# A change to a kernel

A Trainium2 kernel in Tile. Each change is traced through the code before it is run; then its result is given, and at the end why.

## The inputs

From the reference program:

~~~python
D_MODEL = 2048
BATCH = 1
SEQ = 256
DEPTH = 2
N_HEADS_MLA = 16
QK_NOPE_DIM = 128
QK_ROPE_DIM = 64
V_HEAD_DIM = 128
Q_LORA_RANK = 512
KV_LORA_RANK = 512
ROPE_THETA = 10000.0
Q_BLOCK = 128
LRU_WIDTH = D_MODEL
LRU_HEADS = 16
LRU_BLOCK = LRU_WIDTH // LRU_HEADS
CONV_WIDTH = 4
LRU_C = 8.0
D_FF = 4 * D_MODEL
PLE_DIM = 256
EPS = 1e-6
IN_SPLITS = (Q_LORA_RANK, KV_LORA_RANK + QK_ROPE_DIM, LRU_WIDTH, LRU_WIDTH, D_MODEL, D_MODEL)
D_IN = Q_LORA_RANK + KV_LORA_RANK + QK_ROPE_DIM + 2 * LRU_WIDTH + 2 * D_MODEL
kernel_name = 'hybrid_mla_rglru_gated_parallel'
_drawn_inputs = setup_inputs
def setup_inputs(seed: int = 0) -> dict:
    key = jax.random.key(seed)
    ks = jax.random.split(key, 26)
    f32 = jnp.float32
    def nrm(k, shape, fan_in):
        return jax.random.normal(k, shape, f32) * (fan_in ** -0.5)
    def gain(k, shape):
        return 1.0 + 0.02 * jax.random.normal(k, shape, f32)
    u = jax.random.uniform(ks[13], (DEPTH, LRU_WIDTH), f32, minval=0.9, maxval=0.999)
    a0 = u ** (1.0 / LRU_C)
    lru_lambda = jnp.log(a0) - jnp.log1p(-a0)
    return {
        'x': jax.random.normal(ks[0], (BATCH, SEQ, D_MODEL), f32),
        'p': jax.random.normal(ks[1], (DEPTH, BATCH, SEQ, PLE_DIM), f32),
        'positions': jnp.broadcast_to(jnp.arange(SEQ, dtype=jnp.int32)[None, :], (BATCH, SEQ)),
        'g_mix': gain(ks[2], (DEPTH, D_MODEL)),
        'w_in': nrm(ks[3], (DEPTH, D_MODEL, D_IN), D_MODEL),
        'g_q': gain(ks[4], (DEPTH, Q_LORA_RANK)),
        'w_qb': nrm(ks[5], (DEPTH, Q_LORA_RANK, N_HEADS_MLA * (QK_NOPE_DIM + QK_ROPE_DIM)), Q_LORA_RANK),
        'g_kv': gain(ks[6], (DEPTH, KV_LORA_RANK)),
        'w_kvb': nrm(ks[7], (DEPTH, KV_LORA_RANK, N_HEADS_MLA * (QK_NOPE_DIM + V_HEAD_DIM)), KV_LORA_RANK),
        'conv_w': nrm(ks[8], (DEPTH, CONV_WIDTH, LRU_WIDTH), CONV_WIDTH),
        'conv_b': 0.01 * jax.random.normal(ks[9], (DEPTH, LRU_WIDTH), f32),
        'w_a': nrm(ks[10], (DEPTH, LRU_HEADS, LRU_BLOCK, LRU_BLOCK), LRU_BLOCK),
        'b_a': 0.01 * jax.random.normal(ks[11], (DEPTH, LRU_WIDTH), f32),
        'w_x': nrm(ks[12], (DEPTH, LRU_HEADS, LRU_BLOCK, LRU_BLOCK), LRU_BLOCK),
        'b_x': 0.01 * jax.random.normal(ks[14], (DEPTH, LRU_WIDTH), f32),
        'lru_lambda': lru_lambda,
        'w_out': nrm(ks[15], (DEPTH, D_MODEL, D_MODEL), D_MODEL),
        'g_mlp': gain(ks[16], (DEPTH, D_MODEL)),
        'w_up': nrm(ks[17], (DEPTH, D_MODEL, D_FF), D_MODEL),
        'w_down': nrm(ks[18], (DEPTH, D_FF, D_MODEL), D_FF),
        'g_ple': gain(ks[19], (DEPTH, D_MODEL)),
        'w_ple_gate': nrm(ks[20], (DEPTH, D_MODEL, D_MODEL), D_MODEL),
        'w_ple_proj': nrm(ks[21], (DEPTH, PLE_DIM, D_MODEL), PLE_DIM),
        'g_final': gain(ks[22], (D_MODEL,)),
    }
def setup_inputs(seed=0):
    import zlib
    import numpy as np
    out = dict(_drawn_inputs(seed))
    spreads = {}
    factors = {'g_mix': 5.135,
     'g_q': 8.0,
     'g_kv': 8.0,
     'conv_b': 3.309,
     'b_a': 8.0,
     'b_x': 8.0,
     'g_ple': 8.0,
     'g_final': 2.817}
    for name, (base, spread) in spreads.items():
        noise = np.random.default_rng([zlib.crc32(name.encode()), seed]).standard_normal(out[name].shape)
        drawn = base * np.exp(spread * noise) if base else spread * noise
        out[name] = __import__('jax').numpy.asarray(drawn.astype(out[name].dtype))
    for name, factor in factors.items():
        out[name] = (out[name] * factor).astype(out[name].dtype)
    return out
~~~

## The kernel

This version passes the check below. Parts that the changes do not touch are left out, as marked.

~~~python
import math
from collections import deque
from contextlib import ExitStack, nullcontext
from fractions import Fraction
import concourse.bass as bass
import concourse.tile as tile
from concourse import mybir
from concourse._compat import with_exitstack
from concourse.masks import make_causal_mask, make_identity
F32 = mybir.dt.float32
F32R = mybir.dt.float32r
I32 = mybir.dt.int32
AF = mybir.ActivationFunctionType
ALU = mybir.AluOpType
PSUM = bass.MemoryType.PSUM
P = 128
S = 256
D = 2048
KT = D // P
DEPTH = 2
HEADS = 16
GROUPS = HEADS // 2
D_FF = 8192
CHUNKS = D_FF // D
EPS = 1e-6
ROPE_HALF = 32
THETA = 10000.0
SCALE = 192.0 ** -0.5
NEG = -1.0e30
GELU_C = math.sqrt(2.0 / math.pi)
ROUND = 12582912.0
PC = {}
# ... lines 33 to 39 left out
NPC = _c
HALVES_PER_LAYER = 2 * (4 + 4 + 1 + GROUPS * 10 + 16 + CHUNKS * 32 + 18)
_PI = Fraction(
# ... lines 43 to 58 left out
def _centered(x):
    x = x - math.floor(x)
    return x - 1 if x > Fraction(1, 2) else x
@with_exitstack
def trunk_kernel(ctx: ExitStack, tc: tile.TileContext, xT, pT, pos, par, gfin, invf, wu, out, cfg):
    nc = tc.nc
    const = ctx.enter_context(tc.tile_pool(name="const", bufs=1))
    wraw = ctx.enter_context(tc.tile_pool(name="wraw", bufs=cfg.get("raw", 5)))
    wsp = ctx.enter_context(tc.tile_pool(name="wsp", bufs=cfg.get("sp", 3)))
    tmp = ctx.enter_context(tc.tile_pool(name="tmp", bufs=cfg.get("tmp", 6)))
    att = ctx.enter_context(tc.tile_pool(name="att", bufs=1))
    tiny = ctx.enter_context(tc.tile_pool(name="tiny", bufs=4))
    banks = {
        t: (ctx.enter_context(tc.tile_pool(name=f"ps_{t}", bufs=n, space=PSUM)), n)
        for t, n in (("mm", 3), ("s", 2), ("t", 1), ("o", 1), ("r", 1))
    }
    V, A, T, G = nc.vector, nc.scalar, nc.tensor, nc.gpsimd
    def f(ap):
        return ap.bitcast(F32)
# ... lines 78 to 80 left out
    LA, PD = cfg.get("la", 2), cfg.get("pd", 7)
    def load(h):
        t = wraw.tile([P, 1024], F32, tag="raw", name=f"raw{h}")
        nc.sync.dma_start(out=t, in_=wu[h])
        raws[h] = t
    def load_to(h):
        while nxt["dma"] <= min(h, n_halves - 1):
            load(nxt["dma"])
            nxt["dma"] += 1
    E = {"P": 0.0, "V": 0.0, "A": 0.0, "G": 0.0}
    LATENCY = 0.12
    def split_half(h):
        load_to(h)
        src = raws.pop(h)
        hi = wsp.tile([P, 1024], F32R, tag="hi", name=f"hi{h}")
        lo = wsp.tile([P, 1024], F32R, tag="lo", name=f"lo{h}")
        A.activation(hi, src, AF.Copy)
        E["A"] = max(E["A"], E["P"]) + 0.95
        work(E["A"] + LATENCY - 0.3, E["A"])
        V.tensor_tensor(out=lo, in0=src, in1=f(hi), op=ALU.subtract)
        E["V"] = max(E["V"], E["A"] + LATENCY) + 1.14
        halves[h] = (hi, lo, E["V"] + LATENCY)
    jobs, done = [], {}
    WINDOW = cfg.get("window", 2600) / 1000.0
    STALL = cfg.get("stall", 1000) / 1000.0
    class Job:
        def __init__(self, keys, rank, deps, steps):
            self.keys, self.rank, self.deps, self.steps = keys, rank, deps, deque(steps)
            self.ready = E["P"]
        def start(self):
            if self.deps:
                if any(d not in done for d in self.deps):
                    return None
                self.ready = max([self.ready] + [done[d] for d in self.deps])
                self.deps = ()
            eng = self.steps[0][0]
            return max(E[eng], self.ready + LATENCY)
        def step(self, start):
            eng, cost, fn = self.steps.popleft()
            fn()
            E[eng] = self.ready = start + cost
            if not self.steps:
                jobs.remove(self)
                for k in self.keys:
                    done[k] = self.ready
        def force(self):
            for d in self.deps:
                for j in jobs:
                    if d in j.keys:
                        j.force()
                        break
            while self.steps:
                self.step(self.start())
    def later(key, *steps, deps=(), rank=1, also=()):
        job = Job((key, *also), rank, deps, steps)
        at = len(jobs)
        while at and jobs[at - 1].rank > rank:
            at -= 1
        jobs.insert(at, job)
    def need(key):
        if key not in done:
            next(j for j in jobs if key in j.keys).force()
        E["P"] = max(E["P"], done[key] + LATENCY)
    def work(until_v, until_a):
        until = {"V": until_v, "A": until_a, "G": until_v}
        while True:
            best = None
            for j in jobs:
                at = j.start()
                if at is None:
                    continue
                eng = j.steps[0][0]
                idle = at - E[eng]
                if at < until[eng] and (idle < 0.02 or at < E["P"] + STALL) and (best is None or idle < best[0] - 0.02):
# ... lines 155 to 160 left out
    def half():
        h = nxt["used"]
        nxt["used"] += 1
        while nxt["half"] <= min(h + min(LA, max(h - 1, 0)), n_halves - 1):
            split_half(nxt["half"])
            nxt["half"] += 1
        load_to(h + PD)
        EST.append((h, E['P'], E['V'], E['A']))
        work(E["P"] + WINDOW + 0.9, E["P"] + WINDOW)
        hi, lo, at = halves.pop(h)
        E["P"] = max(E["P"], at)
        return hi, lo
    def mm3(o, wh, wl, ah, al, start, stop):
        T.matmul(o, lhsT=wh, rhs=ah, start=start, stop=False)
        T.matmul(o, lhsT=wh, rhs=al, start=False, stop=False)
        T.matmul(o, lhsT=wl, rhs=ah, start=False, stop=stop)
        E["P"] += 0.328
# ... lines 178 to 191 left out
    def bank(tag, name, key):
        pool, bufs = banks[tag]
        last = readers.setdefault(tag, [])
        if len(last) >= bufs:
            need(last[-bufs])
        last.append(key)
        return pool.tile([P, 512], F32, tag=tag, name=name)
    def mm_bank(name, key):
        return bank("mm", name, key)
    def mm_tile(name, key, act):
        ps = mm_bank(name, key)
        for i in range(2):
            mm_half(ps, act, i)
        return ps
    def mm_tiles(name, act, hooks=(), crossed=False):
        ps = []
        for i in range(4):
            t, s = (i % 2, i // 2) if crossed else (i // 2, i % 2)
            if s == 0:
                ps.append(mm_bank(f"{name}_{t}", (name, t)))
            mm_half(ps[t], act, s)
            if s == 1:
                yield t, ps[t]
            if i < len(hooks) and hooks[i] is not None:
                hooks[i]()
    def plus(o, ps):
        d = {}
        def copy():
            d["o"] = o()
            A.activation(d["o"], ps[:, S:512], AF.Copy)
        def add():
            V.tensor_tensor(out=d["o"], in0=ps[:, 0:S], in1=d["o"], op=ALU.add)
        return ("A", 0.27, copy), ("V", 0.36, add)
    def mm_pair(name, act, to, hooks=(), crossed=False):
        d = {}
        def part(t):
            if t == 0:
                d["t"] = to()
            return d["t"][:, t * S:(t + 1) * S]
        for t, ps in mm_tiles(name, act, hooks, crossed):
            later((name, t), *plus(lambda t=t: part(t), ps), deps=((name, 0),) if t else (), rank=-1)
        return d, ((name, 0), (name, 1))
    def dup(r, n=2):
        return r.unsqueeze(1).to_broadcast([P, n, S])
    def wide(t):
        return t.rearrange("p (a s) -> p a s", s=S)
    def t512(name):
        return tmp.tile([P, 512], F32, tag="t", name=name)
    def t256(name):
        return tmp.tile([P, S], F32, tag="h", bufs=cfg.get("tmp2", 3), name=name)
    x = const.tile([P, KT, S], F32, name="x")
    bufA, bufB = (const.tile([P, KT, 2, S], F32R, name=n) for n in ("bufA", "bufB"))
    parT = const.tile([P, DEPTH * NPC], F32, name="parT")
    gf = const.tile([P, KT], F32, name="gf")
# ... lines 246 to 253 left out
    def param(l, n, i=0, w=1):
        c, _ = PC[n]
        c += l * NPC + i
        return parT[:, c:c + w]
    ident = const.tile([P, P], F32, name="ident")
    make_identity(nc, ident)
    ones = const.tile([P, P], F32, name="ones")
    V.memset(ones, 1.0)
    power = const.tile([P, 4], F32, name="power")
    G.memset(power, -0.5)
    mask = const.tile([P, S], F32, name="mask")
    V.memset(mask[:, 0:P], 0.0)
    make_causal_mask(nc, mask[:, P:S], NEG)
    perm = const.tile([P, P], F32, name="perm")
# ... lines 268 to 275 left out
    ropeC = const.tile([P, S], F32, name="ropeC")
    ropeS = const.tile([P, S], F32, name="ropeS")
    def rope_tables():
        fr = const.tile([P, 1], F32, name="invf")
        nc.sync.dma_start(out=fr, in_=invf)
        slots = []
        for n, tag in enumerate(("xch", "xcl", "vh", "vl")):
            w = att.tile([P, 512], F32, tag=tag, name=f"rope_w{n}")
# ... lines 284 to 287 left out
        def ts(*a, **kw):
            ops.append(("V", 0.21, lambda: V.tensor_scalar(*a, **kw)))
        def tt(*a, **kw):
            ops.append(("V", 0.35, lambda: V.tensor_tensor(*a, **kw)))
        def rounded(o, src, by):
            ts(out=o, in0=src, scalar1=by, scalar2=ROUND, op0=ALU.mult, op1=ALU.add)
            ts(out=o, in0=o, scalar1=ROUND, scalar2=None, op0=ALU.subtract)
        def less(o, src, kk, c):
            ops.append(("V", 0.35, lambda: V.scalar_tensor_tensor(out=o, in0=kk, scalar=-c, in1=src, op0=ALU.mult, op1=ALU.add)))
# ... lines 297 to 327 left out
        ops.append(("A", 1.0, lambda: A.activation(ropeC, k2, AF.Sin)))
        later("rope", *ops, rank=2)
    cl = const.tile([P, DEPTH, 16], F32, name="cl")
    cl2 = const.tile([P, DEPTH, 16], F32, name="cl2")
    hba = const.tile([P, DEPTH, 16], F32, name="hba")
    hbx = const.tile([P, DEPTH, 16], F32, name="hbx")
    def lru_constants():
        work_ = t512("lru_c")
        used = [0]
        def t():
            used[0] += 2 * 16
            return work_[:, used[0] - 32:used[0]].rearrange("p (l n) -> p l n", l=DEPTH)
        def both(n):
            c = PC[n][0]
            return parT.rearrange("p (l n) -> p l n", l=DEPTH)[:, :, c:c + 16]
# ... lines 343 to 345 left out
        def ts(out, in0, a, b=None, op0=ALU.mult, op1=ALU.add):
            kw = {} if b is None else {"op1": op1}
            ops.append(("V", 0.09, lambda: V.tensor_scalar(out=out, in0=in0, scalar1=a, scalar2=b, op0=op0, **kw)))
        def tt(out, in0, in1, op=ALU.mult):
            ops.append(("V", 0.1, lambda: V.tensor_tensor(out=out, in0=in0, in1=in1, op=op)))
# ... lines 351 to 367 left out
        ts(cl2, s2, -2.0)
        later("lru_c", *ops)
    class Norm:
        def __init__(self, name, n, parts=1, before=None):
            self.name, self.n, self.parts, self.before = name, n, parts, before
            self.acc, self.adds, self.extra = [None] * parts, [[] for _ in range(parts)], []
            self.tiles = {}
        def squares(self, key, src, i=0, deps=(), rank=1, last=False):
            self.adds[i].append(key)
            d = {}
            def square():
                if self.acc[i] is None:
                    d["sq"] = self.acc[i] = const.tile([P, 512], F32, tag="nacc", bufs=2, name=f"nacc_{self.name}_{i}")
                    d["first"] = True
                else:
                    d["sq"] = t512(f"sq_{self.name}")
                A.activation(d["sq"], src(), AF.Square)
            def add():
                if "first" not in d:
                    V.tensor_tensor(out=self.acc[i], in0=self.acc[i], in1=d["sq"], op=ALU.add)
            def fold():
                a = self.acc[i]
                V.tensor_tensor(out=a[:, 0:S], in0=a[:, 0:S], in1=a[:, S:512], op=ALU.add)
            later(key, ("A", 0.52, square), ("V", 0.6, add), deps=deps, rank=0 if last else rank)
            if last:
                later((self.name, "fold", i), ("V", 0.35, fold), deps=tuple(self.adds[i]), rank=0)
        def tile_squares(self, key, src, deps=(), rank=1):
            self.extra.append(key)
            def square():
                self.tiles[key] = t256(f"sq_{self.name}_{len(self.tiles)}")
                A.activation(self.tiles[key], src(), AF.Square)
            later(key, ("A", 0.3, square), deps=deps, rank=rank)
        def root(self, spread=True, where="r"):
            for i in range(self.parts):
                need((self.name, "fold", i))
            ms = bank(where, f"ms_{self.name}", (self.name, "y"))
            w = 2 * self.parts
            for i in range(self.parts):
                for j in range(2):
                    for n, key in enumerate([None] + self.extra):
                        if n:
                            need(key)
                        src = self.tiles[key] if n else self.acc[i]
                        T.matmul(
                            ms[:, 2 * i + j:2 * i + j + 1], lhsT=src[:, j * P:(j + 1) * P], rhs=ones[:, 0:1],
                            start=n == 0, stop=n == len(self.extra),
                        )
            E["P"] += 0.3 * w
            work = tiny.tile([P, 64], F32, tag="nt", bufs=2, name=f"nt_{self.name}")
            used = [0]
            def t():
                used[0] += w
                return work[:, used[0] - w:used[0]]
            v, y = t(), t()
            ops, src = [], ms[:, 0:w]
            def by_parts(o):
                return o.rearrange("p (n j) -> p n j", j=2)
            if self.before is not None:
                need((self.before.name, "y"))
                b, b2 = self.before.y, t()
                bb, bb2 = (o[:, 0:2].unsqueeze(1).to_broadcast([P, self.parts, 2]) for o in (b, b2))
                ops.append(("V", 0.07, lambda: V.tensor_tensor(out=b2[:, 0:2], in0=b, in1=b, op=ALU.mult)))
                ops.append(("V", 0.07, lambda: V.tensor_tensor(out=by_parts(v), in0=by_parts(ms[:, 0:w]), in1=bb2, op=ALU.mult)))
                src = v
            ops += [
                ("V", 0.07, lambda: V.tensor_scalar(out=v, in0=src, scalar1=1.0 / self.n, scalar2=EPS, op0=ALU.mult, op1=ALU.add)),
                ("G", 0.3 + 0.15 * w, lambda: G.tensor_tensor(out=y, in0=v, in1=power[:, 0:w], op=ALU.pow)),
            ]
            if self.before is not None:
                ops.append(("V", 0.07, lambda: V.tensor_tensor(out=by_parts(y), in0=by_parts(y), in1=bb, op=ALU.mult)))
            self.y = y
            def diagonals():
                self.dg = t512(f"dg_{self.name}")
                for i in range(w):
                    V.tensor_scalar(
                        out=self.dg[:, i * P:(i + 1) * P], in0=ident, scalar1=self.y[:, i:i + 1], scalar2=None, op0=ALU.mult,
                    )
            later((self.name, "y"), *ops, rank=-1)
            if spread:
                later((self.name, "dg"), ("V", 0.15 * w, diagonals), deps=((self.name, "y"),), rank=-1)
        def spread(self):
            need((self.name, "dg"))
            rb = bank("o", f"rb_{self.name}", (self.name, "R"))
            w = 2 * self.parts * P
            T.matmul(rb[:, 0:w], lhsT=ones, rhs=self.dg[:, 0:w], start=True, stop=True)
            E["P"] += 0.9 if w > S else 0.45
            def copy():
                if self.parts == 1:
                    self.R = const.tile([P, S], F32, tag="R", name=f"R_{self.name}")
                else:
                    self.R = t512(f"R_{self.name}")
                A.activation(self.R, rb[:, 0:w], AF.Copy)
            later((self.name, "R"), ("A", 0.3, copy), rank=0)
        def factor(self):
            return ((self.name, "R"),)
    def pair_of(buf, p):
        return buf[:, 2 * p:2 * p + 2, :].rearrange("p a s -> p (a s)")
    def parts(buf, p):
        return tuple(buf[:, 2 * p:2 * p + 2, w, :] for w in range(2))
    def x_split(pair, dst, l, gname, deps=(), rank=1):
        ts = [(param(l, gname, t), x[:, t, :], dst[0][:, t, 0, :], dst[0][:, t, 1, :]) for t in (2 * pair, 2 * pair + 1)]
        def high(t):
            g, src, h, lo = ts[t]
            A.activation(h, src, AF.Copy, scale=g)
        def low(t):
            g, src, h, lo = ts[t]
            V.scalar_tensor_tensor(out=lo, in0=src, scalar=g, in1=f(h), op0=ALU.mult, op1=ALU.subtract)
        for t in range(2):
            later((dst[1], 2 * pair + t), ("A", 0.4, lambda t=t: high(t)), ("V", 0.4, lambda t=t: low(t)), deps=deps[t:t + 1] if len(deps) > 1 else deps, rank=rank)
    PT = tuple(att.tile([P, 512], F32R, name=f"pt_{w}") for w in ("hi", "lo"))
    for w in PT:
        V.memset(f(w[:, 0:P]), 0.0)
    xbuf = att.tile([P, 2, 260], F32, name="xbuf")
    V.memset(xbuf[:, :, 0:4], 0.0)
    def split_steps(d, name, src, tag, cols=512):
        def high():
            d["src"] = src()
            for w in "hl":
                d[w] = att.tile([P, cols], F32R, name=f"{name}{w}", tag=f"{tag}{w}")
            A.activation(d["h"], d["src"], AF.Copy)
        def low():
            V.tensor_tensor(out=d["l"], in0=d["src"], in1=f(d["h"]), op=ALU.subtract)
        return ("A", 0.5 if cols > S else 0.3, high), ("V", 0.6 if cols > S else 0.35, low)
    def rotated(name, y, tag, where="r"):
        sw = bank(where, f"sw_{name}", ("rot", name))
        T.matmul(sw[:, 0:S], lhsT=perm, rhs=y, start=True, stop=True)
        d = {}
        def turn():
            t1, t2 = t256(f"t1_{name}"), t256(f"t2_{name}")
            V.tensor_tensor(out=t1, in0=y, in1=ropeC, op=ALU.mult)
            V.tensor_tensor(out=t2, in0=sw[:, 0:S], in1=ropeS, op=ALU.mult)
            V.tensor_tensor(out=t1, in0=t1, in1=t2, op=ALU.add)
            d["t"] = t1
        later(("rot", name), ("V", 1.1, turn), *split_steps(d, f"{tag}{name}", lambda: d["t"], tag, S), rank=0)
        return d
    BOUNDARY = {0: lambda n: (None, None, None, n.root), 1: lambda n: (None, None, n.spread)}
    def mixer(l, u, mg, norm):
        nl = Norm(f"c{l}", 512, 2, norm)
        raw, cn, late = {}, {}, []
        def dest(i, pr):
            raw[i, pr] = att.tile([P, 512], F32, tag="qk"[i] + "hl"[pr], name=f"raw{i}{pr}_{l}")
            return raw[i, pr]
        hooks = {1: (norm.root, None, None, norm.spread)} if l else {2: (None, norm.root), 3: (norm.spread,)}
        for n in range(4):
            i, pr = divmod(n, 2)
            _, keys = mm_pair(f"c{i}{pr}_{l}", u, lambda i=i, pr=pr: dest(i, pr), hooks.get(n, ()), n == 0)
            if l == n == 0:
                rope_tables()
                lru_constants()
            nl.squares((nl.name, "sq", n), lambda i=i, pr=pr: raw[i, pr], i, deps=keys, last=pr == 1)
        kr = {}
        ps_k = mm_tile(f"kr_{l}", ("kr1", l), u)
        def evac_kr():
            kr["y"] = att.tile([P, S], F32, tag="oT", name=f"ykr_{l}")
            return kr["y"]
        later(("kr1", l), *plus(evac_kr, ps_k), rank=0)
        later(
            ("kr", l), ("V", 0.35, lambda: V.tensor_tensor(out=kr["y"], in0=kr["y"], in1=norm.R, op=ALU.mult)),
            deps=norm.factor() + (("kr1", l),), rank=0,
        )
        nl.root()
        def normed():
            def steps(i, pr):
                d = {}
                def scale():
                    if pr == 0:
                        cn[i] = tuple(att.tile([P, 4, S], F32R, name=f"c{i}{w}_{l}", tag=f"c{i}{w}") for w in ("hi", "lo"))
                    d["v"] = t512(f"cn{i}{pr}_{l}")
                    for t in range(2):
                        V.scalar_tensor_tensor(
                            out=d["v"][:, t * S:(t + 1) * S], in0=raw[i, pr][:, t * S:(t + 1) * S],
                            scalar=param(l, ("g_q", "g_kv")[i], 2 * pr + t), in1=nl.R[:, i * S:(i + 1) * S],
                            op0=ALU.mult, op1=ALU.mult,
                        )
                def high():
                    A.activation(pair_of(cn[i][0], pr), d["v"], AF.Copy)
                def low():
                    V.tensor_tensor(out=pair_of(cn[i][1], pr), in0=d["v"], in1=f(pair_of(cn[i][0], pr)), op=ALU.subtract)
                return ("V", 0.8, scale), ("A", 0.52, high), ("V", 0.6, low)
            for i in (1, 0):
                for pr in range(2):
                    later(("cn", l, i, pr), *steps(i, pr), deps=nl.factor() + ((("cn", l, i, 0),) if pr else ()), rank=0)
        def rot_kr():
            need("rope")
            need(("kr", l))
            kr["rot"] = rotated(f"k{l}", kr["y"], "kr", "o")
        def spread():
            nl.spread()
            normed()
        for g in range(GROUPS):
            group(l, g, u, mg, norm, cn, kr, (
                (None, None, None, spread) if g == 0 else (),
                rot_kr if g == 0 else None,
            ))
    def group(l, g, u, mg, norm, cn, kr, hooks):
        nm = f"{l}_{g}"
        h0 = 2 * g
        t_ = {}
        d_x, k_x = mm_pair(f"xb_{nm}", u, lambda: t512(f"xb_{nm}"), hooks[0])
        def xb():
            V.tensor_tensor(out=xbuf[:, :, 4:260], in0=wide(d_x["t"]), in1=dup(norm.R), op=ALU.mult)
        def conv_first():
            t_["xc"] = att.tile([P, 512], F32, tag="xc", name=f"xc_{nm}")
            for t in range(2):
                A.activation(
                    t_["xc"][:, t * S:(t + 1) * S], xbuf[:, t, 4:260], AF.Identity,
                    bias=param(l, "conv_b", h0 + t), scale=param(l, "conv_w", 48 + h0 + t),
                )
        def conv(j):
            for t in range(2):
                c = t_["xc"][:, t * S:(t + 1) * S]
                V.scalar_tensor_tensor(
                    out=c, in0=xbuf[:, t, j + 1:j + 257], scalar=param(l, "conv_w", 16 * j + h0 + t), in1=c, op0=ALU.mult, op1=ALU.add,
                )
        d_xc = t_["xcs"] = {}
        later(("xb", nm), ("V", 0.6, xb), deps=norm.factor() + k_x + ((("xc", f"{l}_{g - 1}"),) if g else ()), rank=0)
        later(
            ("xc", nm), ("A", 0.8, conv_first), ("V", 0.8, lambda: conv(2)), ("V", 0.8, lambda: conv(1)), ("V", 0.8, lambda: conv(0)),
            *split_steps(d_xc, f"xc{nm}", lambda: t_["xc"], "xc"),
            deps=(("xb", nm),) + ((("rec", f"{l}_{g - 1}"),) if g else ()),
        )
        d_y, k_y = mm_pair(f"yb_{nm}", u, lambda: t512(f"yb_{nm}"))
        def y_evac():
            t_["y"] = att.tile([P, 512], F32, tag="gel", name=f"y_{nm}")
            V.tensor_tensor(out=wide(t_["y"]), in0=wide(d_y["t"]), in1=dup(norm.R), op=ALU.mult)
        def y_square():
            t_["y2"] = t512(f"y2_{nm}")
            A.activation(t_["y2"], t_["y"], AF.Square)
        def y_cube():
            y2 = t_["y2"]
            V.tensor_scalar(out=y2, in0=y2, scalar1=0.044715, scalar2=1.0, op0=ALU.mult, op1=ALU.add)
            V.tensor_tensor(out=y2, in0=y2, in1=t_["y"], op=ALU.mult)
        def y_tanh():
            A.activation(t_["y2"], t_["y2"], AF.Tanh, scale=GELU_C)
        def y_gelu():
            V.scalar_tensor_tensor(out=t_["y"], in0=t_["y2"], scalar=1.0, in1=t_["y"], op0=ALU.add, op1=ALU.mult)
        later(("yb", nm), ("V", 0.6, y_evac), deps=norm.factor() + k_y + ((("rec", f"{l}_{g - 1}"),) if g else ()), rank=0)
        later(
            ("gelu", nm), ("A", 0.52, y_square), ("V", 1.05, y_cube), ("A", 0.52, y_tanh), ("V", 0.6, y_gelu),
            deps=(("yb", nm),),
        )
        def rows(o, w, act, i):
            for k in range(4):
                need(("cn", l, i, k // 2))
                mm3(o, w[0][:, act(k)], w[1][:, act(k)], cn[i][0][:, k, :], cn[i][1][:, k, :], k == 0, k == 3)
        wt = half()
        ps_k = mm_bank(f"k_{nm}", ("k", nm))
        for t in range(2):
            rows(ps_k[:, t * S:(t + 1) * S], wt, lambda k: slice(k * 256 + t * P, k * 256 + (t + 1) * P), 1)
        d_k = t_["k"] = {}
        later(("k", nm), *split_steps(d_k, f"k{nm}", lambda: ps_k, "k"), rank=0)
        hi, lo = half()
        ps_v = mm_bank(f"v_{nm}", ("v", nm))
        for j in range(2):
            o = ps_v[:, j * S:(j + 1) * S]
            for k in range(4):
                ch, cw = (w[:, k, j * P:(j + 1) * P] for w in cn[1])
                wh, wl = hi[:, k * 256:(k + 1) * 256], lo[:, k * 256:(k + 1) * 256]
                T.matmul(o, lhsT=ch, rhs=wh, start=k == 0, stop=False)
                T.matmul(o, lhsT=ch, rhs=wl, start=False, stop=False)
                T.matmul(o, lhsT=cw, rhs=wh, start=False, stop=k == 3)
                E["P"] += 0.328
        d_v = t_["v"] = {}
        later(("v", nm), *split_steps(d_v, f"v{nm}", lambda: ps_v, "v"), rank=0)
        wt = half()
        ps_q = mm_bank(f"q_{nm}", ("q", nm))
        for t in range(2):
            rows(ps_q[:, t * S:(t + 1) * S], wt, lambda k: slice(k * 256 + t * P, k * 256 + (t + 1) * P), 0)
        d_q = t_["q"] = {}
        later(("q", nm), *split_steps(d_q, f"q{nm}", lambda: ps_q, "q"), rank=0)
        if hooks[1] is not None:
            hooks[1]()
        wt = half()
        ps_p = bank("r", f"qr_{nm}", ("qr", nm))
        rows(ps_p[:, 0:S], wt, lambda k: slice(k * P, (k + 1) * P), 0)
        def q_rope():
            t_["yq"] = t256(f"yq_{nm}")
            A.activation(t_["yq"], ps_p[:, 0:S], AF.Copy)
        later(("qr", nm), ("A", 0.26, q_rope), rank=0)
        need(("xc", nm))
        for t in range(2):
            ps_l = bank("s", f"lru{t}_{nm}", ("lru", t, nm))
            sl = slice(t * S, (t + 1) * S)
            for w in range(2):
                c = slice(512 + (2 * w + t) * P, 512 + (2 * w + t + 1) * P)
                mm3(ps_l[:, w * S:(w + 1) * S], wt[0][:, c], wt[1][:, c], d_xc["h"][:, sl], d_xc["l"][:, sl], True, True)
            def gates(t, ps_l, sl):
                if t == 0:
                    for n in ("tha", "thx", "ee"):
                        t_[n] = t512(f"{n}_{nm}")
                A.activation(t_["tha"][:, sl], ps_l[:, 0:S], AF.Tanh, bias=hba[:, l, h0 + t:h0 + t + 1], scale=0.5)
                A.activation(t_["thx"][:, sl], ps_l[:, S:512], AF.Tanh, bias=hbx[:, l, h0 + t:h0 + t + 1], scale=0.5)
            def decay(t, sl):
                c, c2 = cl[:, l, h0 + t:h0 + t + 1], cl2[:, l, h0 + t:h0 + t + 1]
                A.activation(t_["ee"][:, sl], t_["tha"][:, sl], AF.Exp, bias=c, scale=c)
                A.activation(t_["tha"][:, sl], t_["tha"][:, sl], AF.Tanh, bias=c2, scale=c2)
            later(("lru", t, nm), ("A", 0.6, lambda t=t, ps_l=ps_l, sl=sl: gates(t, ps_l, sl)), deps=("lru_c",), rank=0)
            later(
                ("decay", t, nm), ("A", 1.0, lambda t=t, sl=sl: decay(t, sl)),
                deps=(("lru", t, nm),) + ((("lru", 0, nm),) if t else ()),
            )
        def rec_a():
            am1 = t_["ee"]
            t_["zz"] = t512(f"zz_{nm}")
            V.scalar_tensor_tensor(out=am1, in0=t_["ee"], scalar=1.0, in1=t_["tha"], op0=ALU.add, op1=ALU.mult)
            V.scalar_tensor_tensor(out=t_["zz"], in0=am1, scalar=2.0, in1=am1, op0=ALU.add, op1=ALU.mult)
        def rec_s():
            A.activation(t_["zz"], t_["zz"], AF.Sqrt, scale=-0.25)
        def rec_b():
            V.tensor_scalar(out=t_["ee"], in0=t_["ee"], scalar1=1.0, scalar2=None, op0=ALU.add)
            V.memset(wide(t_["ee"])[:, :, 0:1], 0.0)
            V.scalar_tensor_tensor(out=t_["thx"], in0=t_["thx"], scalar=1.0, in1=t_["xc"], op0=ALU.add, op1=ALU.mult)
        def rec_c():
            V.tensor_tensor(out=t_["thx"], in0=t_["thx"], in1=t_["zz"], op=ALU.mult)
            hh = t_["hh"] = att.tile([P, 512], F32, tag="rec", name=f"hh_{nm}")
            V.tensor_tensor_scan(out=hh, data0=t_["ee"], data1=t_["thx"], initial=0.0, op0=ALU.mult, op1=ALU.add)
        def rec_d():
            V.tensor_tensor(out=t_["hh"], in0=t_["hh"], in1=t_["y"], op=ALU.mult)
        later(
            ("rec", nm), ("V", 1.3, rec_a), ("A", 1.8, rec_s), ("V", 1.0, rec_b), ("V", 1.3, rec_c), ("V", 0.6, rec_d),
            deps=(("decay", 0, nm), ("decay", 1, nm), ("gelu", nm)) + (((mg[1], h0 - 1),) if g else ()),
        )
        def rot_q():
            need(("qr", nm))
            t_["qr"] = rotated(f"q{nm}", t_["yq"], "qr")
        def scores(t):
            for k in (("k", nm), ("q", nm), ("rot", f"q{nm}"), ("rot", f"k{l}")):
                need(k)
            s = bank("s", f"s{t}_{nm}", ("p", t, nm))
            b = 64 * t
            kk = [t_["k"][w][:, t * S:(t + 1) * S] for w in "hl"]
            kr_ = [kr["rot"][w][b:b + 64, :] for w in "hl"]
            for j in (1, 0):
                o = s[:, (1 - j) * S:(2 - j) * S]
                q = [t_["q"][w][:, t * S + j * P:t * S + (j + 1) * P] for w in "hl"]
                qr = [t_["qr"][w][b:b + 64, j * P:(j + 1) * P] for w in "hl"]
                for n, (a, c) in enumerate(((q, kk), (qr, kr_))):
                    mm3(o, a[0], a[1], c[0], c[1], n == 0, n == 1)
            cols = (slice(0, S), slice(S, S + P))
            w = {}
            def mask_max():
                w["sm"] = t512(f"sm{t}_{nm}")
                w["st"] = tiny.tile([P, 8], F32, tag="st", name=f"st{t}_{nm}")
                for n, c in enumerate(cols):
                    V.tensor_tensor_reduce(
                        out=w["sm"][:, c], in0=s[:, c], in1=mask[:, n * P:S], scale=1.0, scalar=-3.0e38,
                        op0=ALU.add, op1=ALU.max, accum_out=w["st"][:, n:n + 1],
                    )
                V.tensor_scalar(out=w["st"][:, 2:4], in0=w["st"][:, 0:2], scalar1=-SCALE, scalar2=None, op0=ALU.mult)
            def expo():
                e = t_["p", t] = att.tile([P, 384], F32, tag=f"p{t}", name=f"p{t}_{nm}")
                for n, c in enumerate(cols):
                    A.activation(e[:, c], w["sm"][:, c], AF.Exp, bias=w["st"][:, 2 + n:3 + n], scale=SCALE, accum_out=w["st"][:, 4 + n:5 + n])
            def scale():
                V.reciprocal(w["st"][:, 6:8], w["st"][:, 4:6])
                e = t_["p", t]
                for n, c in enumerate(cols):
                    V.tensor_scalar(out=e[:, c], in0=e[:, c], scalar1=w["st"][:, 6 + n:7 + n], scalar2=None, op0=ALU.mult)
            later(("p", t, nm), ("V", 0.75, mask_max), ("A", 0.65, expo), ("V", 0.5, scale), rank=-1)
        def turned(t):
            need(("p", t, nm))
            e = t_["p", t]
            pt = bank("t", f"pt{t}_{nm}", ("pt", t, nm))
            T.transpose(pt[:, 256:384], e[:, 256:384], ident)
            T.transpose(pt[:, 384:512], e[:, 0:128], ident)
            T.transpose(pt[:, 128:256], e[:, 128:256], ident)
            def high():
                A.activation(PT[0][:, P:512], pt[:, P:512], AF.Copy)
            def low():
                V.tensor_tensor(out=PT[1][:, P:512], in0=pt[:, P:512], in1=f(PT[0][:, P:512]), op=ALU.subtract)
            later(("pt", t, nm), ("A", 0.4, high), ("V", 0.5, low), rank=-2)
        def values(t):
            need(("pt", t, nm))
            need(("v", nm))
            o = bank("o", f"o{t}_{nm}", ("o", t, nm))
            h, lo = PT
            for j, c in ((0, slice(S, 512)), (1, slice(0, S))):
                cc = slice(j * S + t * P, j * S + (t + 1) * P)
                mm3(o[:, 0:S], t_["v"]["h"][:, cc], t_["v"]["l"][:, cc], h[:, c], lo[:, c], j == 0, j == 1)
            def evac():
                if t == 0:
                    t_["oT"] = att.tile([P, 512], F32, tag="oT", name=f"oT_{nm}")
                A.activation(t_["oT"][:, t * S:(t + 1) * S], o[:, 0:S], AF.Copy)
            later(("o", t, nm), ("A", 0.27, evac), rank=-1)
        def values0():
            values(0)
            turned(1)
        d_gr, k_gr = mm_pair(f"gr_{nm}", u, lambda: t512(f"gr_{nm}"), (rot_q, None, lambda: scores(0), lambda: scores(1)))
        def gate_steps(d, name):
            def evac():
                t_[name] = d["t"]
                V.tensor_tensor(out=wide(t_[name]), in0=wide(t_[name]), in1=dup(norm.R), op=ALU.mult)
            def tanh():
                A.activation(t_[name], t_[name], AF.Tanh, scale=0.5)
            return ("V", 0.6, evac), ("A", 0.52, tanh)
        def rec_gated():
            V.scalar_tensor_tensor(out=t_["hh"], in0=t_["gr"], scalar=1.0, in1=t_["hh"], op0=ALU.add, op1=ALU.mult)
        later(("gr", nm), *gate_steps(d_gr, "gr"), deps=norm.factor() + k_gr, rank=0)
        later(("recg", nm), ("V", 0.6, rec_gated), deps=(("gr", nm), ("rec", nm)))
        d_ga, k_ga = mm_pair(f"ga_{nm}", u, lambda: t512(f"ga_{nm}"), (lambda: turned(0), values0, lambda: values(1)))
        def merge_steps(t0, n):
            c = slice(t0 * S, (t0 + n) * S)
            cv, ca = (0.6, 0.52) if n > 1 else (0.35, 0.3)
            h, lo = (mg[0][:, h0 + t0:h0 + t0 + n, w, :] for w in range(2))
            def gated():
                V.scalar_tensor_tensor(out=t_["ga"][:, c], in0=t_["ga"][:, c], scalar=1.0, in1=t_["oT"][:, c], op0=ALU.add, op1=ALU.mult)
            def merged():
                V.scalar_tensor_tensor(out=t_["ga"][:, c], in0=t_["hh"][:, c], scalar=0.5, in1=t_["ga"][:, c], op0=ALU.mult, op1=ALU.add)
            def high():
                A.activation(h, wide(t_["ga"][:, c]), AF.Copy, scale=0.5)
            def low():
                V.scalar_tensor_tensor(out=lo, in0=wide(t_["ga"][:, c]), scalar=0.5, in1=f(h), op0=ALU.mult, op1=ALU.subtract)
            return ("V", cv, gated), ("V", cv, merged), ("A", ca, high), ("V", cv, low)
        later(("ga", nm), *gate_steps(d_ga, "ga"), deps=norm.factor() + k_ga, rank=0)
        deps = (("ga", nm), ("recg", nm), ("o", 0, nm), ("o", 1, nm))
        if g < GROUPS - 1:
            later((mg[1], h0), *merge_steps(0, 2), deps=deps, also=((mg[1], h0 + 1),))
        else:
            for t in range(2):
                later((mg[1], h0 + t), *merge_steps(t, 1), deps=deps, rank=0)
    def residual(name, act, after):
        def add(ps, t):
            V.tensor_tensor(out=x[:, t, :], in0=ps[:, 0:S], in1=x[:, t, :], op=ALU.add)
            V.tensor_tensor(out=x[:, t, :], in0=ps[:, S:512], in1=x[:, t, :], op=ALU.add)
        for pr in range(8):
            keys = tuple((f"{name}_{pr}", t) for t in range(2))
            for t, ps in mm_tiles(f"{name}_{pr}", act, (), pr == 0):
                later(keys[t], ("V", 0.8, lambda ps=ps, t=2 * pr + t: add(ps, t)), rank=-1)
            if after is not None:
                after(pr, keys)
    def mlp(l, a, hid, norm, after):
        for c in range(CHUNKS):
            h_ = (hid, f"hid{l}_{c}")
            for pr in range(8):
                nm = f"{l}_{c}_{pr}"
                if c == CHUNKS - 1 and pr in (1, 5):
                    (ple_fetch, ple_rows)[pr // 5](l)
                d_u, k_u = mm_pair(f"up{nm}", a, lambda nm=nm: t512(f"upr{nm}"), BOUNDARY.get(8 * c + pr, lambda n: ())(norm), pr == 0)
                def steps(d, pr, nm):
                    h, lo = parts(hid, pr)
                    def evac():
                        V.scalar_tensor_tensor(out=wide(d["t"]), in0=wide(d["t"]), scalar=0.0, in1=dup(norm.R), op0=ALU.max, op1=ALU.mult)
                    def square():
                        d["sq"] = t512(f"ups{nm}")
                        A.activation(h, wide(d["t"]), AF.Square)
                        A.activation(d["sq"], d["t"], AF.Square)
                    def low():
                        V.tensor_tensor(out=lo, in0=wide(d["sq"]), in1=f(h), op=ALU.subtract)
                    return evac, square, low
                evac, square, low = steps(d_u, pr, nm)
                later(("up", nm), ("V", 0.6, evac), deps=norm.factor() + k_u, rank=0)
                later((h_[1], 2 * pr), ("A", 1.04, square), ("V", 0.6, low), deps=(("up", nm),), also=((h_[1], 2 * pr + 1),))
            residual(f"down{l}_{c}", h_, after if c == CHUNKS - 1 else None)
    pe_in = {}
    def ple_fetch(l):
        pe_in["raw"] = att.tile([P, 512], F32, tag="oT", name=f"praw{l}")
        nc.sync.dma_start(out=wide(pe_in["raw"]), in_=pT[l])
    def ple_rows(l):
        later(("pe", l), *split_steps(pe_in, f"pe{l}", lambda: pe_in["raw"], "k"), rank=2)
    def ple(l, a, norm, after, hooks, by_tile=None):
        need(("pe", l))
        ph, pl = (pe_in[w].rearrange("p (a s) -> p a s", s=S) for w in "hl")
        for pr in range(8):
            nm = f"{l}_{pr}"
            if pr % 2 == 0:
                hi, lo = half()
                pps = []
                for e in range(2):
# ... lines 836 to 840 left out
                    pps.append(pp)
            def steps(d, pp, xs):
                def scale():
                    V.tensor_tensor(out=wide(d["t"]), in0=wide(d["t"]), in1=dup(norm.R, d["t"].shape[1] // S), op=ALU.mult)
                def tanh():
                    A.activation(d["t"], d["t"], AF.Tanh, scale=0.5)
                def mul():
                    V.scalar_tensor_tensor(out=d["t"], in0=d["t"], scalar=1.0, in1=pp, op0=ALU.add, op1=ALU.mult)
                def add():
                    V.scalar_tensor_tensor(out=xs, in0=d["t"], scalar=0.5, in1=xs, op0=ALU.mult, op1=ALU.add)
                return scale, tanh, mul, add
            if by_tile and pr == 7:
                for t in range(2):
                    ps = mm_tile(f"pg{nm}_{t}", ("pg1", nm, t), a)
                    d = {}
                    def part(d, t):
                        d["t"] = t256(f"pgt{nm}_{t}")
                        return d["t"]
                    scale, tanh, mul, add = steps(d, pps[1][:, t * S:(t + 1) * S], x[:, 14 + t, :])
                    later(("pg1", nm, t), *plus(lambda d=d, t=t: part(d, t), ps), rank=-3)
                    later(
# ... lines 862 to 865 left out
            else:
                hook = BOUNDARY[pr](norm) if pr < 2 else hooks(pr)
                d, keys = mm_pair(f"pg{nm}", a, lambda nm=nm: t512(f"pgt{nm}"), hook, pr == 0)
                scale, tanh, mul, add = steps(d, pps[pr % 2], pair_of(x, pr))
                later(
                    ("pg", nm), ("V", 0.6, scale), ("A", 0.52, tanh), ("V", 0.6, mul), ("V", 0.6, add),
                    deps=norm.factor() + keys,
                )
                after(pr, (("pg", nm),))
    def main():
        def follow(dst, l, gname, norm):
            def after(pr, keys):
                x_split(pr, dst, l, gname, deps=keys, rank=0 if pr == 7 else 1)
                norm.squares((norm.name, "sq", pr), lambda: pair_of(x, pr), deps=keys, last=pr == 7)
            return after
        n_mix = Norm("mix0", D)
        u = (bufA, "u_mix0")
        for pr in range(8):
            x_split(pr, u, 0, "g_mix", rank=0)
        for pr in range(8):
# ... lines 886 to 904 left out
    def finish(pr, keys):
        fin.squares(("fin", "sq", pr), lambda: pair_of(x, pr), deps=keys, last=pr == 6)
        def gained():
            xg = rows_["xg", pr] = t512(f"xg{pr}")
            for t in range(2):
                A.activation(xg[:, t * S:(t + 1) * S], x[:, 2 * pr + t, :], AF.Copy, scale=gf[:, 2 * pr + t:2 * pr + t + 1])
        later(("xg", pr), ("A", 0.8, gained), deps=keys)
    def last_tile(t, key):
        fin.tile_squares(("fin", "tile", t), lambda: x[:, 14 + t, :], deps=(key,), rank=-3)
        if t == 0:
            rows_["xg", 7] = t512("xg7")
        def gained():
            A.activation(rows_["xg", 7][:, t * S:(t + 1) * S], x[:, 14 + t, :], AF.Copy, scale=gf[:, 14 + t:15 + t])
        later(("xg", 7, t), ("A", 0.4, gained), deps=(key,), rank=-2)
        if t == 0:
            turn_rows(6)
    def turn(pt, at, xg, t):
        for j in range(2):
            T.transpose(pt[:, at + j * P:at + (j + 1) * P], xg[:, t * S + j * P:t * S + (j + 1) * P], ident)
    def rows_tile(j, hf, q):
        if (j, hf) not in rows_:
            rows_[j, hf] = att.tile([P, 1024], F32, tag=("c0hi", "c0lo", "c1hi", "c1lo")[2 * hf + j], name=f"rows{j}{hf}")
        return rows_[j, hf][:, q * S:(q + 1) * S]
# ... lines 928 to 932 left out
        def copy():
            hf, q = divmod(pr, 4)
            for j in range(2):
                A.activation(
                    rows_tile(j, hf, q).rearrange("p (t c) -> p t c", t=2),
                    pt.rearrange("p (t j c) -> p j t c", t=2, j=2)[:, j], AF.Copy,
                )
        later(("rows", pr), ("A", 0.6, copy))
    def final():
        for t in range(2):
# ... lines 943 to 945 left out
            def copy(pt, t):
                for j in range(2):
                    o, i = rows_tile(j, 1, 3)[:, t * P:(t + 1) * P], pt[:, j * P:(j + 1) * P]
                    A.activation(o, i, AF.Copy)
            later(("rows", 7, t), ("A", 0.4, lambda pt=pt, t=t: copy(pt, t)), rank=-1)
            if t == 0:
                fin.root(False, "t")
        need((fin.name, "y"))
        for t in range(2):
# ... lines 955 to 965 left out
def _features(v):
    import numpy as np
    return np.ascontiguousarray(v.reshape(-1, P).T)
def _blocks(w):
    k, c = w.shape
    return w.reshape(k // P, P, c // P, P).transpose(2, 1, 0, 3).reshape(c // P, P, k)
def _rows(w):
    k, c = w.shape
    return w.reshape(k // P, P, c).transpose(1, 0, 2).reshape(P, -1)
def _weight_halves(a):
# ... lines 976 to 978 left out
    def put(w):
        out[n[0]] = w
        n[0] += 1
    def blocks(w, crossed=False):
        order = [(t, s) for t in range(len(w)) for s in range(2)]
        if crossed:
            order[0:4] = [(t, s) for s in range(2) for t in range(2)]
        for t, s in order:
            put(w[t][:, 1024 * s:1024 * (s + 1)])
    for l in range(DEPTH):
        w = a["w_in"][l]
        cq, ckv, kr = w[:, 0:512], w[:, 512:1024], w[:, 1024:1088]
        xb, yb, ga, gr = (_blocks(w[:, 1088 + i * D:1088 + (i + 1) * D]) for i in range(4))
        blocks(_blocks(cq), True)
        blocks(_blocks(ckv))
# ... lines 994 to 997 left out
        for g in range(GROUPS):
            h = slice(2 * g, 2 * g + 2)
            blocks(xb[h])
            blocks(yb[h])
            put(_rows(kvb[:, h, 0:128].reshape(512, 256)))
# ... lines 1003 to 1019 left out
CFG = {}
EST = []
def kernel(**inputs):
# ... lines 1023 to 1036 left out
    arrays = {
# ... lines 1038 to 1042 left out
        "invf": np.tile(invf, 4).reshape(P, 1),
# ... lines 1044 to 1046 left out
    args = [
        nc.dram_tensor(n, v.shape, mybir.dt.from_np(v.dtype), kind="ExternalInput").ap()
        for n, v in arrays.items()
    ]
    o = nc.dram_tensor("y", (2, P, D), F32, kind="ExternalOutput").ap()
# ... lines 1052 to 1056 left out
~~~

## The check

Each version is built for the chip and then run in the instruction-level simulator with its race detector on. The run must end, and the outputs must be finite and agree with the reference within bounds. A version can fail by a data race, a semaphore race, a deadlock, NaN or inf, wrong values, a read of memory that it has not written, or a refusal by the build. The simulator fills memory that was never written with NaN and refuses most reads of bytes that still belong to an earlier tile. Tile gives a tile its slot at its first write; tiles of one tag take their slots in the order in which the code first writes them, while other ready work may be reordered; a deadlock over slots is found when the kernel is built. The race detector takes semaphore waits and drains, with what follows from them, as order. Queue order serves between TensorE's matmuls and transposes, except in the row-tile case below; on another engine it does not order a compute instruction's write after an earlier compute instruction's read, whatever the distance. It also counts as data races, when nothing orders them, two engines on one PSUM bank and 32-partition quadrant, reads included; two matmuls from different row tiles of one tiling mode into one bank and quadrant; and two Pool instructions in which different Q7 cores both read or both write the same 16 partitions, the cores being counted from each operand's start partition. A wait on an engine's compute instruction covers its earlier compute instructions. Most reads of SBUF or PSUM bytes last written under another tensor's name are refused, padding included.

## Change 1, to the kernel above

~~~diff
--- before.py
+++ after.py
@@ -525,17 +525,16 @@
             ("kr", l), ("V", 0.35, lambda: V.tensor_tensor(out=kr["y"], in0=kr["y"], in1=norm.R, op=ALU.mult)),
             deps=norm.factor() + (("kr1", l),), rank=0,
         )
-        nl.root()
         def normed():
             def steps(i, pr):
                 d = {}
                 def scale():
-                    if pr == 0:
+                    if i not in cn:
                         cn[i] = tuple(att.tile([P, 4, S], F32R, name=f"c{i}{w}_{l}", tag=f"c{i}{w}") for w in ("hi", "lo"))
-                    d["v"] = t512(f"cn{i}{pr}_{l}")
+                    d["v"] = raw[i, pr]
                     for t in range(2):
                         V.scalar_tensor_tensor(
-                            out=d["v"][:, t * S:(t + 1) * S], in0=raw[i, pr][:, t * S:(t + 1) * S],
+                            out=d["v"][:, t * S:(t + 1) * S], in0=d["v"][:, t * S:(t + 1) * S],
                             scalar=param(l, ("g_q", "g_kv")[i], 2 * pr + t), in1=nl.R[:, i * S:(i + 1) * S],
                             op0=ALU.mult, op1=ALU.mult,
                         )
@@ -546,7 +545,7 @@
                 return ("V", 0.8, scale), ("A", 0.52, high), ("V", 0.6, low)
             for i in (1, 0):
                 for pr in range(2):
-                    later(("cn", l, i, pr), *steps(i, pr), deps=nl.factor() + ((("cn", l, i, 0),) if pr else ()), rank=0)
+                    later(("cn", l, i, pr), *steps(i, pr), deps=nl.factor(), rank=0)
         def rot_kr():
             need("rope")
             need(("kr", l))
@@ -556,7 +555,7 @@
             normed()
         for g in range(GROUPS):
             group(l, g, u, mg, norm, cn, kr, (
-                (None, None, None, spread) if g == 0 else (),
+                (nl.root, None, spread) if g == 0 else (),
                 rot_kr if g == 0 else None,
             ))
     def group(l, g, u, mg, norm, cn, kr, hooks):
@@ -584,7 +583,7 @@
         later(
             ("xc", nm), ("A", 0.8, conv_first), ("V", 0.8, lambda: conv(2)), ("V", 0.8, lambda: conv(1)), ("V", 0.8, lambda: conv(0)),
             *split_steps(d_xc, f"xc{nm}", lambda: t_["xc"], "xc"),
-            deps=(("xb", nm),) + ((("rec", f"{l}_{g - 1}"),) if g else ()),
+            deps=("rope", ("xb", nm)) + ((("rec", f"{l}_{g - 1}"),) if g else ()),
         )
         d_y, k_y = mm_pair(f"yb_{nm}", u, lambda: t512(f"yb_{nm}"))
         def y_evac():
@@ -628,7 +627,7 @@
                 T.matmul(o, lhsT=cw, rhs=wh, start=False, stop=k == 3)
                 E["P"] += 0.328
         d_v = t_["v"] = {}
-        later(("v", nm), *split_steps(d_v, f"v{nm}", lambda: ps_v, "v"), rank=0)
+        later(("v", nm), *split_steps(d_v, f"v{nm}", lambda: ps_v, "v"), deps=("rope",), rank=0)
         wt = half()
         ps_q = mm_bank(f"q_{nm}", ("q", nm))
         for t in range(2):
~~~

### Trace

**1. Hunks in order.**
- The inline `nl.root()` after the kr tile goes.
- In `scale`, `cn[i]` is created under `if i not in cn`. `d["v"]` becomes `raw[i, pr]` (att tags qh, ql, kh, kl) in place of a `t512`, so the scaling is in place.
- The four `("cn", l, i, pr)` jobs lose pr 1's dependency on pr 0.
- Group 0's first hooks become `(nl.root, None, spread)`, touching PSUM tags r and o.
- `("xc", nm)` gains the dependency "rope" (tags xch, xcl).
- `("v", nm)` gains "rope" (tags vh, vl).

**2. Moved root: what does it read, and is that written?**
`root` starts with `need((self.name, "fold", i))` for i = 0, 1. Each fold depends on its two square jobs, and each square depends on the pair's `plus` keys. All of these are registered in the n = 0..3 loop, before any group. `need((self.before.name, "y"))` wants the outer norm's y. In layer 0 `norm.root` is a hook at n = 2; in layer 1 it is the first hook at n = 1. Both are earlier. The source `acc[i]` is the nacc tag with 2 buffers. Between the old place and the new one no further `squares` call occurs, so no nacc tile beyond this norm's two is asked for. The reads are covered.

**3. Hook indices.**
`mm_tiles` runs i = 0..3 uncrossed: (t, s) = (0,0), (0,1), (1,0), (1,1). After i = 0 `hooks[0]` is `nl.root`, called with no argument, so `where="r"`. After i = 1 the t = 0 pair is yielded and the hook is None. After i = 2 `spread` runs; i = 3 is past the length 3 and is skipped.
Does root land inside an open accumulation? `mm_half` is left out. However, `plus` takes `ps[:, 0:S]` and `ps[:, S:512]` as separate addends, and root's matmuls go to tag r, another bank from mm. As the Trainium skill's PSUM page states, a first matmul clears bits only in its own bank and quadrants, so an mm bank is untouched even if something were open. The four root matmuls are single ones with start and stop (extra is empty); each overwrites its own column, and clearing bits leaves the other columns' data alone.

**4. PSUM rotation.**
Tag r, one buffer: outer `ms` (key norm y), then `ms_nl` (key nl y), then `qr`, then `sw_q`. Each `bank` call needs the previous key, and nl y is registered at i = 0, long before `qr`.
Tag o: outer `rb` (norm R), `rb_nl` (nl R), then `sw_k` from `rot_kr`, then o0. `nl.spread` first needs `(nl, "dg")`, registered by root at i = 0, so the lookup in `need` finds a job. That order is sound.

**5. In-place scale: who else reads raw?**
Once `plus` has filled it, the readers of `raw[i, pr]` are the Square activation, finished in code before root's folds, and then `scale`, `high`, `low`. `scale` writes `d["v"][:, t*S:(t+1)*S]` from the identical slice. Both inputs are in SBUF with 128 partitions from partition 0, so the quadrants match. Overlap is complete rather than partial, and two tensor inputs rule out the 2-port mode that the VectorE page warns about. The scalar is a `[P, 1]` fp32 column, as before. The ScalarE Square read before the VectorE write is a dependency on the tile, which Tile turns into a wait. `high` reads the scaled raw on ScalarE, and `low` subtracts the rounded high part from the same raw. No step squares raw again, so values are unchanged.

**6. Longer life of raw against its tags.**
raw now lives until `low`. The next tile in kh, kl is `("k", nm)` of group 0. Before that job is registered, `rows(..., 1)` runs k = 0..3 with `need(("cn", l, 1, k // 2))`, so pr 0 and pr 1 with i = 1 have emitted all three steps. For qh, ql, `rows(..., 0)` before `("q", nm)` needs cn 0,0 and 0,1 likewise. So all raw accesses stand in the code before the successor's first write, and the successor waits on a release that depends only on earlier code. No cycle.
In layer 1 raw follows the pe split (kh, kl) and group 7's q tiles, as it did before.

**7. Dropped pr dependency.**
Could pr 1 run before pr 0 and find no tile? `if i not in cn` creates it in whichever `scale` comes first; the other reuses it. `high` and `low` write `2*pr:2*pr+2`, disjoint halves, so both halves are written after both jobs. `rows` needs both by k = 2. The v matmuls use `cn[1]` directly for k = 0..3, after the k rows have needed both. `cn` is fresh per `mixer`, so layer 1 cannot pick up layer 0's tiles. Filled in time.

**8. `nl.R`.**
The closure reads `nl.R` at step time. The deps are `nl.factor()`, that is (nl, "R"), whose `copy` sets it. `normed()` is called right after `nl.spread()`, so the key is registered. Group 0's k `rows` comes after the yb pair, well behind.

**9. Tag t, six slots.**
dg_nl and R_nl enter at about the same place as before, now around xb's tile. dg's last reader is the spread matmul. R's last readers are the four scales, which need no further t tile now that `t512("cn…")` is gone. In the old form scale wrote a t tile while holding R; that coupling is removed. xb's tile depends on norm R, which is a const tile with parts = 1. Pressure falls; no loop of holders appears. The lru_c tile's holder is in an unaltered job, with some lines unseen.

**10. The "rope" dependencies.**
`rope_tables` places its four workspaces in xch, xcl, vh, vl, and is registered at l = n = 0 under key "rope". Could a dep on it starve? `start` returns None until "rope" is in `done`. For group 0, `rot_kr` does `need("rope")` after q and before `need(("xc", nm))`; force recurses through deps anyway. After that "rope" stays in `done`, and for all later groups and layer 1 the test passes at once.
Holding v back keeps `ps_v` in an mm bank. With three banks, `ps_q` needs yb_1, gr_0 needs k, and gr_1 needs v. Both gr allocations come after `rot_kr`, so v can be forced. Holding xc back delays group 1's xb, which depends on ("xc", group 0); that xc was needed before the lru matmuls. The new deps put all rope workspace accesses in code before the successors' first writes, which removes a possible slot cycle. Rope's middle lines are left out, but its last op is `A.activation(ropeC, k2, AF.Sin)` and the key is set only after it.

**11. Dependency tuples.**
`deps=("rope", ("xb", nm)) + (...)` and `deps=("rope",)` are tuples of keys; "rope" is compared by `d in j.keys`, where keys is `("rope",)`, a tuple and not a string, so there is no substring match. `deps=nl.factor()` is a one-tuple. These are well formed.

**12. Weighing.**
No certain or possible fault was followed to an end. The riskiest new access is the in-place write of raw and its longer stay in kh/kl and qh/ql; `need(("cn", l, i, k // 2))` in `rows` closes it. What risk remains is a slot cycle in tag t through retimed jobs with unseen lines. The forecast is that the version runs to the end with matching values.

Verdict before the run: it passes the check (chance of passing: 90 in 100).

### Result

The version passed the check.

## Why change 1 passed

A near version deadlocked:

~~~text
DeadlockException: Deadlock detected!
Tile v0_0l_1062 (needed by I-1064, InstTensorTensor from kernel.py::489) is waiting for a slot of tag 'vl' of pool 'att' (bufs=1); all of that tag's slots are held by rope_w3_297.
Tile raw36_1110 (needed by I-1111, InstDMACopy from kernel.py::84) is waiting for a slot of tag 'raw' of pool 'wraw' (bufs=5); all of that tag's slots are held by raw31_927, raw32_955, raw33_980, raw34_1020, raw35_1059.
If the tiles on a line above must be live at the same time, raise bufs= for their tag or give some of them another tag.
  line 1051, in kernel: with tile.TileContext(nc) as tc:
~~~

From that version to this one:

~~~diff
--- before.py
+++ after.py
@@ -584,5 +584,5 @@
             ("xc", nm), ("A", 0.8, conv_first), ("V", 0.8, lambda: conv(2)), ("V", 0.8, lambda: conv(1)), ("V", 0.8, lambda: conv(0)),
             *split_steps(d_xc, f"xc{nm}", lambda: t_["xc"], "xc"),
-            deps=(("xb", nm),) + ((("rec", f"{l}_{g - 1}"),) if g else ()),
+            deps=("rope", ("xb", nm)) + ((("rec", f"{l}_{g - 1}"),) if g else ()),
         )
         d_y, k_y = mm_pair(f"yb_{nm}", u, lambda: t512(f"yb_{nm}"))
@@ -628,5 +628,5 @@
                 E["P"] += 0.328
         d_v = t_["v"] = {}
-        later(("v", nm), *split_steps(d_v, f"v{nm}", lambda: ps_v, "v"), rank=0)
+        later(("v", nm), *split_steps(d_v, f"v{nm}", lambda: ps_v, "v"), deps=("rope",), rank=0)
         wt = half()
         ps_q = mm_bank(f"q_{nm}", ("q", nm))
~~~

The weakest place is att's one-buffer slots, which `rope_tables` borrows: `("xch", "xcl", "vh", "vl")` become `rope_w0` to `rope_w3`, and group 0's xc and v splits reuse those tags. The "rope" job has rank 2 and `work` may interleave it. ("v", nm) has rank 0 and is registered before `rot_kr` reaches `need("rope")`, so without a dependency its `low` can be emitted while rope steps are still queued.

The near version did this: `v0_0l` wanted 'vl', held by `rope_w3`. Likely the remaining uses of `rope_w3` stood later in the code than that Vector subtract, so the slot could not be freed; the message does not name those instructions. The full 'raw' tag is likely a consequence.

With `deps=("rope",)`, `start` returns None until "rope" is in `done`, and `force` forces the owner first. All rope accesses then precede the first writes of vh and vl, and the xc dependency does the same for xch and xcl. The xc line alone was not run.

The kernel before the change lacked both dependencies; likely only the modelled timing kept rope ahead there. The rule of first writes in code order is the checker's; the one-buffer clash is in the message.

On a chip. No chip run of this version is shown, and a pass in the simulator leaves that open.

The trace in hindsight. Step 10 decided it: it found the shared tags xch, xcl, vh and vl, and that "rope" in `deps` puts every rope access before the successors' first writes, removing a slot cycle. The near run shows that cycle was real, at 'vl'. Its bank count holds: q waits on yb_1, gr_0 on k, gr_1 on v. Step 12 ranks the in-place raw write as riskiest and leaves tag t open; the build that finished settles the t doubt, and the fragile spot was the one in step 10. Steps 3, 9 and 10 touch left-out lines (`mm_half`, `lru_constants`, `rope_tables`).

To carry over. When a change retimes deferred jobs that reuse a one-buffer tag borrowed earlier by set-up work, check that each reusing job depends on the set-up's completion key, and does not merely come after it in the modelled timing.
